# A change to a kernel

A Trainium2 kernel in Tile. Each change is traced through the code before it is run; then its result is given, and at the end why.

## The inputs

From the reference program:

~~~python
D_MODEL = 1024
BATCH = 1
SEQ = 512
DEPTH = 1
M_HEADS = 4
M_HEAD_DIM = 256
M_WIDTH = M_HEADS * M_HEAD_DIM
M_CHUNK = 64
CONV_WIDTH = 4
N_HEADS = 8
N_KV_GROUPS = 2
N_HPG = N_HEADS // N_KV_GROUPS
N_HEAD_DIM = 64
N_WIDTH = N_HEADS * N_HEAD_DIM
N_KV_WIDTH = N_KV_GROUPS * N_HEAD_DIM
CMP_BLOCK = 32
CMP_STRIDE = 16
CMP_HIDDEN = 128
SEL_BLOCK = 64
SEL_TOPK = 16
WINDOW = 512
Q_BLOCK = 128
ROPE_THETA = 500000.0
ROPE_DIM = N_HEAD_DIM // 4
NORM_EPS = 1e-6
NEG = -1e30
FORCE = 1e9
IN_SPLITS = (
    ("m_q", M_WIDTH), ("m_k", M_WIDTH), ("m_v", M_WIDTH), ("m_o", M_WIDTH), ("m_z", M_WIDTH),
    ("m_i", M_HEADS), ("m_f", M_HEADS),
    ("n_q", N_WIDTH), ("n_kc", N_KV_WIDTH), ("n_vc", N_KV_WIDTH),
    ("n_ks", N_KV_WIDTH), ("n_vs", N_KV_WIDTH), ("n_kw", N_KV_WIDTH), ("n_vw", N_KV_WIDTH),
    ("n_g", 3 * N_HEADS), ("n_z", N_WIDTH),
    ("g_a", D_MODEL), ("g_b", D_MODEL),
)
IN_WIDTH = sum(w for _, w in IN_SPLITS)
DN_HEAD_DIM = 128
CHUNK = 64
def setup_inputs(seed=0):
    out = dict(first_inputs(seed))
    for name, value in second_inputs(seed + 1).items():
        if name != "x":
            out[name + "_2"] = value
    return out
def setup_inputs(seed=0):
    import zlib
    import numpy as np
    out = dict(_drawn_inputs(seed))
    spreads = {}
    factors = {'norm_g': 2.865,
     'conv_q_b': 27.632,
     'conv_k_b': 34.373,
     'b_igate': 64.0,
     'mh_norm_g': 6.565,
     'cmp_pos_k': 8.0,
     'cmp_w1_k': 3.3,
     'cmp_w2_k': 3.124,
     'cmp_pos_v': 6.101,
     'b_nsa_gate': 8.0,
     'ada_b_2': 6.422,
     'norm_g_2': 3.548,
     'a_log_2': 2.925,
     'dn_norm_g_2': 8.0,
     'pool_scale_2': 3.86}
    for name, (base, spread) in spreads.items():
        noise = np.random.default_rng([zlib.crc32(name.encode()), seed]).standard_normal(out[name].shape)
        drawn = base * np.exp(spread * noise) if base else spread * noise
        out[name] = __import__('jax').numpy.asarray(drawn.astype(out[name].dtype))
    for name, factor in factors.items():
        out[name] = (out[name] * factor).astype(out[name].dtype)
    return out
~~~

## The kernel

This version passes the check below. Parts that the changes do not touch are left out, as marked.

~~~python
import math
from contextlib import ExitStack
import numpy as np
import concourse.bass as bass
import concourse.tile as tile
from concourse import mybir
F32 = mybir.dt.float32
F32R = mybir.dt.float32r
BF16 = mybir.dt.bfloat16
I32 = mybir.dt.int32
AF = mybir.ActivationFunctionType
OP = mybir.AluOpType
AX = mybir.AxisListType
PSUM = bass.MemoryType.PSUM
P = 128
T = 512
D = 1024
NT = T // P
KT = D // P
EPS = 1e-6
NEG = -1e30
FH = 2816
NH = FH // P
DIL = 7
def consts():
    i = np.arange(P)
    le = (i[:, None] <= i[None, :]).astype(np.float32)
    gt = (i[:, None] > i[None, :]).astype(np.float32)
    parts = [("ident", np.eye(P)), ("le", le), ("gt", gt),
             ("negl", np.where(i[None, :] > i[:, None], NEG, 0.0)),
             ("negt", np.where(i[:, None] > i[None, :], NEG, 0.0)),
             ("tri2", np.concatenate([i[:, None] < i[None, :], i[:, None] <= i[None, :]], 1))]
    lev = []
    for l in range(DIL):
        b = 1 << l
        same = (i[:, None] // (2 * b)) == (i[None, :] // (2 * b))
        low = same & ((i[:, None] // b) % 2 == 1) & ((i[None, :] // b) % 2 == 0)
        lev.append(low)
    parts.append(("lev", np.concatenate(lev, 1)))
    parts.append(("lev0t", lev[0].T))
    cm = np.zeros((P, NT, 32))
    rv = np.zeros((P, NT))
    for t in range(NT):
        tq = t * P + i
        n = np.arange(32)
        ok = (n[None, :] * 16 + 31 <= tq[:, None]) & (n[None, :] < 31)
        cm[:, t] = np.where(ok, 0.0, NEG)
        rv[:, t] = tq >= 31
    parts.append(("cmask", cm.reshape(P, -1)))
    parts.append(("crow", rv))
    pw = np.zeros((4, 16), np.float32)
    for g, w in enumerate((2, 4, 8, 16)):
        pw[g] = 1.0 / np.minimum(np.arange(1, 17, dtype=np.float32), np.float32(w))
    parts.append(("pinv", np.broadcast_to(pw.reshape(1, 64), (P, 64))))
    inv = np.power(np.float32(500000.0), -np.arange(8, dtype=np.float32) * np.float32(2.0 / 16))
    parts.append(("inv", np.broadcast_to(inv.reshape(1, 8), (P, 8))))
    off, o = {}, 0
    for n, a in parts:
        off[n] = (o, o + a.shape[1])
        o += a.shape[1]
    return off, np.ascontiguousarray(np.concatenate([np.asarray(a, np.float32) for _, a in parts], 1))
def col(v):
    v = np.asarray(v)
    return v.reshape(-1, P).T
def row(v):
    v = np.asarray(v).reshape(1, -1)
    return np.broadcast_to(v, (P, v.shape[1]))
def fm(w):
    w = np.asarray(w)
    k, n = w.shape
    return np.ascontiguousarray(
        w.reshape(k // P, P, n // P, P).transpose(2, 1, 0, 3).reshape(n // P, P, k))
def tm(w, width):
    w = np.asarray(w)
    k, n = w.shape
    return np.ascontiguousarray(
        w.reshape(k // P, P, n // width, width).transpose(2, 1, 0, 3).reshape(n // width, P, (k // P) * width))
COLS = {}
def prep(a):
# ... lines 80 to 85 left out
    at = 0
# ... lines 87 to 118 left out
    cols = [("norm_g", col(a["norm_g"][0])), ("final_norm_g", col(a["final_norm_g"])),
# ... lines 120 to 129 left out
            ("dng", col(a["dn_norm_g_2"][0])), ("psc", col(a["pool_scale_2"][0]))]
    at = 0
    for n, c in cols:
        COLS[n] = (at, at + c.shape[1])
        at += c.shape[1]
    r["cols"] = np.ascontiguousarray(np.concatenate([c for _, c in cols], 1))
    return r
class Group:
    def __init__(self, src, width, kts, xs, evac, token_major=False, pre=None, halves=False):
        self.src, self.width, self.kts, self.xs, self.evac = src, width, kts, xs, evac
        self.token_major, self.pre, self.halves = token_major, pre, halves
        n = 1024 // width
        self.pieces = [(k, min(n, kts - k)) for k in range(0, kts, n)]
class Call:
    def __init__(self, fn):
        self.fn = fn
        self.pieces = []
class Builder:
    def __init__(self, ctx, tc, A, out, coff, dbg=None):
        self.tc, self.nc, self.A, self.out, self.dbg = tc, tc.nc, A, out, dbg
        self.coff = coff
        pool = lambda n, b, **k: ctx.enter_context(tc.tile_pool(name=n, bufs=b, **k))
        self.cp = pool("consts", 1)
        self.sl = pool("slots", 73)
        self.wr = pool("wraw", 3)
        self.wp = pool("wsplit", 3)
        self.sm = pool("small", 4)
        self.dp = pool("dram", 1, space=bass.MemoryType.DRAM)
        self.pg = pool("pg", 4, space=PSUM)
        self.pb = pool("pb", 4, space=PSUM)
        self.side, self.bg = [], []
        self.hold = None
        self.flags = set()
        self.rate = 1
    def slot(self, name, n=512, dt=F32):
        return self.sl.tile([P, n], dt, tag="s", name=name)
    def bank(self, name):
        return self.pb.tile([P, 512], F32, tag="b", name=name)
    def small(self, n, name, bufs=None):
        return self.sm.tile([P, n], F32, tag=f"m{n}", name=name, bufs=bufs or (1 if n > 70 else 2 if n > 64 else 4))
    def const(self, n, name, dt=F32):
        return self.cp.tile([P, n], dt, name=name)
    def act(self, out, in_, f=AF.Copy, bias=0.0, scale=1.0, **k):
        return self.nc.scalar.activation(out, in_, f, bias=bias, scale=scale, **k)
    def tt(self, out, a, b, op, eng=None):
        return (eng or self.nc.vector).tensor_tensor(out, a, b, op)
    def ts(self, out, a, s1, s2, op0, op1=None, eng=None):
        return (eng or self.nc.vector).tensor_scalar(out, a, s1, s2, op0=op0, **({"op1": op1} if op1 is not None else {}))
    def stt(self, out, a, s, b, op0, op1, **k):
        return self.nc.vector.scalar_tensor_tensor(out, a, s, b, op0=op0, op1=op1, **k)
    def mm(self, out, lhsT, rhs, start=True, stop=True, **k):
        return self.nc.tensor.matmul(out, lhsT, rhs, start=start, stop=stop, **k)
    def tr(self, out, in_):
        return self.nc.tensor.transpose(out, in_, self.ident)
    def c(self, name, a=0, b=None):
        o, e = COLS[name]
        return self.cols[:, o + a:(e if b is None else o + b)]
    def k(self, name):
        o, e = self.coff[name]
        return self.cst[:, o:e]
    def pow(self, out, in_, n):
        self.nc.gpsimd.tensor_tensor(out, in_, self.mhalf[:, 0:n], OP.pow)
    def show(self, name, ap, n=None):
        if self.dbg is not None:
            self.dbg(self, name, ap)
    def side_step(self):
        done = 0
        for g in list(self.side):
            if done >= self.rate:
                break
# ... lines 200 to 212 left out
    def drain(self):
        while self.side:
            if not self.side_step():
                raise RuntimeError("side work waits for nothing")
    def wait(self, *names):
        while not all(n in self.flags for n in names):
            yield "w"
    def later(self, f, *a):
        if self.hold is None:
            f(*a)
        else:
            self.hold.append((f, a))
    def release(self):
        held, self.hold = self.hold, None
        for f, a in held:
            f(*a)
    def load(self, upto):
        while self.loaded < min(upto, len(self.todo)):
            g, k, n = self.todo[self.loaded]
            raw = self.wr.tile([P, 1024], F32, tag="wr", name="wr")
            w = n * g.width
            self.nc.sync.dma_start(raw[:, :w], g.src[:, k * g.width:k * g.width + w])
            self.raws[self.loaded] = raw
            self.loaded += 1
    def part(self, upto):
        while self.parted < min(upto, len(self.todo)):
# ... lines 239 to 243 left out
            hi = self.wp.tile([P, 1024], F32R, tag="wh", name="wh")
            lo = self.wp.tile([P, 1024], F32R, tag="wl", name="wl")
# ... lines 246 to 249 left out
    def run(self, plan, ahead_dma=3, ahead_split=2):
# ... lines 251 to 253 left out
        self.raws, self.parts = {}, {}
        i = 0
        for g in plan:
# ... lines 257 to 262 left out
            for k0, n in g.pieces:
# ... lines 264 to 267 left out
                if g.token_major:
                    for t in range(NT):
                        if k0 == 0:
                            ps[t] = self.pg.tile([P, 512], F32, tag="g", name="pg")
# ... lines 272 to 284 left out
                elif g.halves:
                    if k0 == 0:
                        ps = [self.pg.tile([P, 512], F32, tag="g", name="pg") for _ in range(2)]
# ... lines 288 to 300 left out
                else:
                    if k0 == 0:
                        ps[0] = self.pg.tile([P, 512], F32, tag="g", name="pg")
# ... lines 304 to 332 left out
        self.ident = self.k("ident")
# ... lines 334 to 341 left out
    def rows_to_bcast(self, cols4, name):
        b = self.bank(name)
        for t in range(NT):
            self.mm(b[:, t * P:(t + 1) * P], cols4[:, t:t + 1].to_broadcast([P, P]), self.ident)
        return b
    def colsum(self, sq, ps, c0):
        for t in range(NT):
            self.mm(ps[:, c0 + t:c0 + t + 1], sq[:, t * P:(t + 1) * P], self.ones[:, 0:1])
    def sq_add(self, name, x, scale=1.0):
        nc = self.nc
        acc = getattr(self, name, None)
        if acc is None:
            acc = self.slot(name)
            self.act(acc, x, AF.Square, scale=scale)
            setattr(self, name, acc)
        else:
            s = self.slot("sq")
            self.act(s, x, AF.Square, scale=scale)
            self.tt(acc, acc, s, OP.add, eng=nc.gpsimd)
    def rstd(self, ps, c0, name):
        v = self.small(NT, name + "v")
        self.ts(v, ps[:, c0:c0 + NT], 1.0 / D, EPS, OP.mult, OP.add)
        r = self.small(NT, name)
        self.pow(r, v, NT)
        return r
    def u_add(self, f, x, g, shift=None):
        hi, lo = self.slot("uh", 514, F32R), self.slot("ul", 514, F32R)
        self.act(hi[:, 0:512], x, AF.Copy, scale=g)
        self.stt(lo[:, 0:512], x, g, hi[:, 0:512].bitcast(F32), OP.mult, OP.subtract)
        if shift is not None:
            self.act(hi[:, 512:514], shift[0][:, f:f + 1].bitcast(F32).to_broadcast([P, 2]))
            self.nc.vector.tensor_copy(lo[:, 512:514], shift[1][:, f:f + 1].bitcast(F32).to_broadcast([P, 2]))
        self.u.append((hi, lo))
    def unorm(self, pa, pb):
        t = self.slot("un")
        self.tt(t[:, 0:256], pa[:, 0:256], self.rbc[:, 0:256], OP.mult)
        self.tt(t[:, 256:512], pb[:, 0:256], self.rbc[:, 256:512], OP.mult)
        sw = self.small(1, "sw")
        self.nc.vector.tensor_copy(sw, pb[:, 256:257])
        return t, sw
# ... lines 382 to 436 left out
    def start_norm(self, i):
        def f():
            self.hold = []
            self.rbc = None
            self.side.insert(0, self.norm(i))
        return Call(f)
    def until(self, *flags):
        def f():
            while not all(x in self.flags for x in flags):
                if not self.side_step():
                    raise RuntimeError(f"nothing brings {flags}")
        return Call(f)
    def free(self, *names):
        def f():
            for n in names:
                setattr(self, n, None)
        return Call(f)
    def split(self, src, name, scale=None):
        hi, lo = self.slot(name + "h", 512, F32R), self.slot(name + "l", 512, F32R)
        if scale is None:
            self.act(hi, src)
            self.tt(lo, src, hi.bitcast(F32), OP.subtract)
        else:
            self.act(hi, src, AF.Copy, scale=scale)
            self.stt(lo, src, scale, hi.bitcast(F32), OP.mult, OP.subtract)
        return hi, lo
    def conv(self, ps, w, b, out, add=None):
# ... lines 464 to 494 left out
        def load(i):
            if i < 144:
                ws[i] = self.slot("adaw")
                nc.sync.dma_start(ws[i], self.A["ada"][i // 2, :, i % 2 * 512:(i % 2 + 1) * 512])
# ... lines 499 to 528 left out
    def rope_tables(self):
# ... lines 530 to 556 left out
        self.cos, self.sin = res
    def rope(self, dst, src, t, shape):
        a, b = shape
        bc = lambda x: x[:, t, None, None, :].to_broadcast([P, a, b, 8])
# ... lines 561 to 570 left out
    def block1(self):
        nc = self.nc
        sides = self.side
        def begin():
            self.setup()
            self.u, self.nacc = [], None
            for kt in range(KT):
                self.u_add(kt, self.x[kt], self.c("norm_g", kt, kt + 1))
                self.sq_add("nacc", self.x[kt])
            self.rope_tables()
        xs = lambda: self.h
        W = self.A
# ... lines 583 to 585 left out
        def ev_nq(t, ps):
            q, qr = self.slot("nq"), self.slot("nqr")
            self.act(q, ps)
            v = lambda x: x.rearrange("p (a b d) -> p a b d", a=2, b=4)
            self.act(v(qr)[:, :, :, 16:64], v(ps)[:, :, :, 16:64])
            self.rope(v(qr), v(q), t, (2, 4))
            self.nq[t], self.nqr[t] = q, qr
            self.flags.add(("nq", t))
# ... lines 594 to 609 left out
        def ev_nz(t, ps):
            self.nzs[t] = self.slot("nzs")
            th = self.slot("nzt")
            self.act(th, ps, AF.Tanh, scale=0.5)
            self.stt(self.nzs[t], th, 1.0, ps, OP.add, OP.mult)
            self.flags.add(("nz", t))
        self.ct = {}
        def ev_c(j):
            def f(ps):
                s = self.slot("cT")
                self.act(s, ps)
                self.ct[j] = s
                self.flags.add(("c", j))
            return f
        self.mq, self.mk, self.mv = {}, {}, {}
        def ev_conv(dst, wn, bn, f):
            def g(ps):
                o = self.slot("mqk")
                self.conv(ps, self.c(wn, f * 4, f * 4 + 4), self.c(bn, f, f + 1), o)
                dst[f] = o
                self.flags.add((wn, f))
            return g
        def ev_v(h):
            def f(t, ps):
                if t % 2 == 0:
                    self.mv[h, t // 2] = self.slot("mv", 514).rearrange("p (t d) -> p t d", t=2)
                    nc.gpsimd.memset(self.mv[h, t // 2][:, :, 256:257], 1.0)
                r = self.rcol[:, t:t + 1] if h < 2 else 1.0
                self.act(self.mv[h, t // 2][:, t % 2, 0:256], ps[:, 0:256], AF.Copy, scale=r)
                if h == 0:
                    self.stt(self.gif[:, t * 8:t * 8 + 8], ps[:, 256:264], r, self.c("bif"), OP.mult, OP.add)
                    self.stt(self.gng[:, t * 24:t * 24 + 24], ps[:, 264:288], r, self.c("bng"), OP.mult, OP.add)
                self.flags.add(("v", h, t))
            return f
        self.to, self.oz = {}, {}
        def ev_o(h):
            def f(t, ps):
                if t % 2 == 0:
                    self.to[h, t // 2] = self.slot("to")
                self.act(self.to[h, t // 2][:, (t % 2) * 256:(t % 2) * 256 + 256], ps, AF.Tanh, scale=0.5)
            return f
        def ev_z(h):
            def f(t, ps):
                th = self.slot("tz", 256)
                self.act(th, ps, AF.Tanh, scale=0.5)
                self.stt(th, th, 1.0, ps, OP.add, OP.mult)
                o = self.to[h, t // 2][:, (t % 2) * 256:(t % 2) * 256 + 256]
                self.stt(o, o, 1.0, th, OP.add, OP.mult)
                self.flags.add(("oz", h, t))
            return f
        plan = []
        G = lambda *a, **k: plan.append(Group(*a, **k))
        start = lambda g: Call(lambda: sides.append(g()))
        def rate(n):
            plan.append(Call(lambda: setattr(self, "rate", n)))
# ... lines 665 to 693 left out
        def ev_g(key):
            def f(ps):
                s = self.slot("tg")
                self.act(s, ps, AF.Tanh, scale=0.5)
                self.tg[key] = s
            return f
        self.ma, self.mg = {}, {}
        def ev_ba(f):
            def g(ps):
                s = self.slot("ma")
                self.stt(s, self.tg.pop(("a", f)), 1.0, ps, OP.add, OP.mult)
                self.ma[f] = s
            return g
        def ev_bb(f):
            def g(ps):
                s = self.slot("mb")
                self.stt(s, self.tg.pop(("b", f)), 1.0, ps, OP.add, OP.mult)
                self.tt(s, s, self.ma.pop(f), OP.add)
                self.mg[f] = self.split(s, "mg")
            return g
# ... lines 714 to 725 left out
        def ada_done():
            while self.bg:
                self.side_step()
            self.u, self.nacc, self.nacc2, self.x = [], None, None, {}
        plan.append(Call(ada_done))
        def pre_out(f):
            def g():
                s = self.slot("xr")
                nc.scalar.dma_start(s, W["xt"][:, f])
                self.x[f] = s
            return g
        def ev_out(f):
            def g(ps):
                s = self.x[f]
                self.stt(s, ps, 0.5, s, OP.mult, OP.add)
                self.sq_add("nacc", s)
                self.u_add(f, s, self.A_[0][:, f:f + 1], self.SS[0])
                self.sq_add("nacc2", s, scale=self.c("final_norm_g", f, f + 1))
            return g
# ... lines 745 to 747 left out
    def compress(self):
        nc = self.nc
        self.vbd = []
        for j in range(2):
            yield from self.wait(("c", j))
            kk = self.slot("kk", 528)
            ev, od = self.slot("ce", 256), self.slot("co", 256)
# ... lines 755 to 811 left out
    def nsa(self):
        nc = self.nc
        yield from self.wait(("v", 0, 3))
        gt = self.small(96, "gt")
        self.act(gt, self.gng, AF.Tanh, scale=0.5)
        self.nsg = self.const(96, "nsg")
        self.ts(self.nsg, gt, 0.25, 0.25, OP.mult, OP.add)
        qT, qrT = {}, {}
        kT = [self.slot("kT") for _ in range(4)]
        for t in range(NT):
            yield from self.wait(("kv", t))
            ps = self.bank("kTp")
            for p in range(4):
# ... lines 825 to 829 left out
        for t in range(NT):
            yield from self.wait(("nq", t))
            for src, dst in ((self.nq, qT), (self.nqr, qrT)):
                ps = self.bank("qTp")
# ... lines 834 to 838 left out
                yield
        yield from self.wait("cmp")
        yn = {}
        gate = lambda t, j: self.nsg[:, t * 24 + j:t * 24 + 24:3]
# ... lines 843 to 881 left out
        qT = None
# ... lines 883 to 887 left out
        O, sums = {}, {}
        def st_a(t, ty, h0):
            n = nb[t]
            w = (t + 1) * P
# ... lines 892 to 907 left out
            pend[t, ty, h0] = pp
        def st_b(t, ty, h0):
            n = nb[t] * (t + 1)
            pp = pend.pop((t, ty, h0))
            ps = self.bank("sPT")
            for i in range(n):
                self.tr(ps[:, i * P:(i + 1) * P], pp[:, i * P:(i + 1) * P])
            pt = self.slot("sPT")
            nc.vector.tensor_copy(pt[:, :n * P], ps[:, :n * P])
            pend[t, ty, h0] = pt
        def st_c(t, ty, h0):
            pt = pend.pop((t, ty, h0))
            if h0 == 0:
# ... lines 921 to 945 left out
        self.show("yn", yn[1])
        yield from self.wait(("nz", 3))
        for t in range(NT):
            self.tt(yn[t], yn[t], self.nzs[t], OP.mult)
# ... lines 950 to 959 left out
    def mlstm_gates(self):
        nc = self.nc
        yield from self.wait(("v", 0, 3))
        v = self.gif.rearrange("p (t g h) -> p t g h", t=NT, g=2)
        li = self.const(16, "li")
# ... lines 965 to 989 left out
        ps = self.bank("gcol")
# ... lines 991 to 1005 left out
    def mlstm(self):
        nc = self.nc
        yield from self.wait("mgates")
        self.ya = []
        for h in range(4):
            yield from self.wait(("ckw", 2 * h + 1), ("v", h, 3))
            R = self.bank("mR")
            self.mm(R, self.ident[0:4, h:h + 1].to_broadcast([4, P]), self.rrow)
# ... lines 1014 to 1016 left out
            E = {}
# ... lines 1018 to 1049 left out
            E = None
# ... lines 1051 to 1061 left out
            self.stt(sc, sc, 0.25, rd, OP.mult, OP.mult)
            yield from self.wait(("oz", h, 3))
            for i in range(NT):
                o = hn[i // 2][:, (i % 2) * 256:(i % 2 + 1) * 256]
# ... lines 1066 to 1079 left out
    def ffn(self, j, i):
        def ev_in(f, up):
            def g(ps):
                if not up:
                    self.gp = ps
                    return
                th = self.slot("fth")
                self.act(th, self.gp, AF.Tanh, scale=0.5)
                self.stt(th, th, 1.0, self.gp, OP.add, OP.mult)
                s = self.slot("fa")
                self.tt(s, th, ps, OP.mult)
                self.gp = None
                self.act_[f] = self.split(s, "fa")
            return g
        def ev_u(f, up):
            def g(pa, pb):
                t, sw = self.unorm(pa, pb)
                if not up:
                    th, hs = self.slot("fth"), self.small(1, "hs")
                    self.ts(hs, sw, 0.5, None, OP.mult)
                    self.act(th, t, AF.Tanh, bias=hs, scale=0.5)
                    self.ts(t, t, sw, None, OP.add)
                    self.stt(th, th, 1.0, t, OP.add, OP.mult)
                    self.gp = th
                    return
                self.stt(t, t, sw, self.gp, OP.add, OP.mult)
                self.gp = None
                self.act_[f] = self.split(t, "fa")
            return g
        def ev_out(f):
            def g(ps):
                s = self.x[f]
                self.stt(s, ps, self.G_[i][:, f:f + 1], s, OP.mult, OP.add)
                self.sq_add("nacc", s)
                if i == 0:
                    self.u_add(f, s, self.A_[1][:, f:f + 1], self.SS[1])
            return g
        plan = []
        W = self.A
        def begin():
            self.act_ = {}
            self.rate = 1
# ... lines 1122 to 1133 left out
        def half():
            self.h = None
            self.u, self.nacc = [], None
# ... lines 1137 to 1141 left out
    def final(self):
        b = self.bank("n4")
        self.colsum(self.nacc, b, 0)
        r = self.rstd(b, 0, "r1")
        bc = self.rows_to_bcast(r, "r1b")
        for f in range(KT):
            s = self.slot("fin")
            self.stt(s, self.x[f], self.c("final_g2", f, f + 1), bc, OP.mult, OP.mult)
            (self.nc.sync if f % 2 else self.nc.scalar).dma_start(self.out[:, f], s)
    def mixer(self):
        nc = self.nc
        W = self.A
        plan = []
        sides = self.side
        xs = lambda: self.h
        G = lambda *a, **k: plan.append(Group(*a, **k))
# ... lines 1158 to 1160 left out
        self.junk = self.const(P, "junk")
        def ev_z(j):
            def f(t, ps):
                if j == 0:
                    self.zs[t] = [self.slot("zs"), self.slot("zs")]
                    nc.vector.tensor_copy(self.ba[:, t * 16:t * 16 + 16], ps[:, 0:16])
                    parts = [(16, 260, 0)]
                else:
                    parts = [(0, 260, j * 260 - 16)]
                th = self.slot("zt")[:, 0:260]
                self.act(th, ps, AF.Tanh, scale=0.5)
                c0, c1, at = parts[0]
                while c0 < c1:
                    n = min(c1 - c0, 512 - at % 512)
                    self.stt(self.zs[t][at // 512][:, at % 512:at % 512 + n], th[:, c0:c0 + n], 1.0,
                             ps[:, c0:c0 + n], OP.add, OP.mult)
                    c0, at = c0 + n, at + n
                if t == 3:
                    self.flags.add(("z", j))
            return f
        self.qkv = {}
        def ev_qkv(s, h):
            def f(ps, pb=None):
                o = self.slot("dqkv")
                i = s * 8 + h
                sw = None
                if pb is not None:
                    ps, sw = self.unorm(ps, pb)
                self.conv(ps, self.c("cw2", i * 4, i * 4 + 4), None, o, sw)
                self.qkv[s, h] = o
                self.flags.add(("qkv", s, h))
            return f
        self.xp = {}
        def ev_xp(g):
            def f(ps, pb=None):
                s = self.slot("xp", 528)
                nc.gpsimd.memset(s[:, 0:16], 0.0)
                if pb is None:
                    self.act(s[:, 16:], ps)
                else:
                    t, sw = self.unorm(ps, pb)
                    self.act(s[:, 16:], t, AF.Identity, bias=sw)
                self.pool_group(g, s)
            return f
        self.tg, self.mb, self.mg, self.pl = {}, {}, {}, {}
        def ev_g(key):
            def f(ps):
                s = self.slot("tg")
                self.act(s, ps, AF.Tanh, scale=0.5)
                self.tg[key] = s
            return f
        def ev_pp(f):
            def g(ps):
                s = self.slot("mb")
                self.stt(s, self.tg.pop(("p", f)), 1.0, ps, OP.add, OP.mult)
                self.mb[f] = s
            return g
        def ev_dp(f):
            def g(ps):
                s = self.slot("ma")
                self.stt(s, self.tg.pop(("d", f)), 1.0, ps, OP.add, OP.mult)
                self.tt(s, s, self.mb.pop(f), OP.add)
                self.mg[f] = self.split(s, "mg")
            return g
        def ev_out(f):
            def g(ps):
                s = self.x[f]
                self.stt(s, ps, self.G_[1][:, f:f + 1], s, OP.mult, OP.add)
                self.sq_add("nacc", s)
                self.u_add(f, s, self.A_[2][:, f:f + 1], self.SS[2])
            return g
        keep = self.dp.tile([P, KT, 512], F32, name="xkeep")
        def keep_x():
            for f in range(KT):
                nc.sync.dma_start(keep[:, f], self.x[f])
            self.x = {}
            yield
        self.keep_x = keep_x
        def pre_out(f):
            def g():
                self.x[f] = self.slot("xr")
                nc.sync.dma_start(self.x[f], keep[:, f])
            return g
        def load_pw():
            self.pw = self.slot("pw")
            nc.scalar.dma_start(self.pw, W["m_pw"])
        def rate(n):
            return Call(lambda: setattr(self, "rate", n))
        self.dn = {}
        plan.append(Call(load_pw))
        plan.append(rate(3))
        rest = [(W["m_x"][g], P, KT, xs, ev_xp(g)) for g in range(4)]
        for f in range(KT):
            rest.append((W["m_g"][f], P, KT, xs, ev_g(("p", f))))
            rest.append((W["m_pp"][f], P, 4, lambda: self.pl, ev_pp(f)))
        rest += [(W["m_g"][8 + f], P, KT, xs, ev_g(("d", f))) for f in range(KT)]
        us = lambda: self.u
        plan.append(self.start_norm(1))
        for h in range(8):
            for s in (1, 0, 2):
                if h == 0:
                    G(W["m_qkv"][s * 8], P, KT, us, ev_qkv(s, 0), halves=True)
                else:
                    G(W["m_qkv"][s * 8 + h], P, KT, xs, ev_qkv(s, h))
            if h == 0:
                for g in range(2):
                    w = rest.pop(0)
                    G(w[0], P, KT, us, w[4], halves=True)
                plan.append(self.until(("h", 1)))
                plan.append(self.free("u", "rbc"))
                plan.append(start(self.delta_gates))
                G(W["m_z"][0], 260, KT, xs, ev_z(0), True)
            plan.append(Call(lambda h=h: sides.append(self.delta(h))))
            if h < 3:
                G(W["m_z"][h + 1], 260, KT, xs, ev_z(h + 1), True)
            n = 0 if h == 0 else 2 if h < 2 else 3
            for _ in range(n):
                G(*rest.pop(0))
        for r in rest:
            G(*r)
        plan.append(Call(self.drain))
        def free_h():
            self.h = None
            self.u, self.nacc = [], None
        plan.append(Call(free_h))
        for f in range(KT):
            G(W["m_dp"][f], P, KT, lambda: self.dn, ev_dp(f))
        for f in range(KT):
            G(W["m_o"][f], P, KT, lambda: self.mg, ev_out(f), pre=pre_out(f))
        return plan
    def pool_group(self, g, s):
# ... lines 1292 to 1294 left out
        ta = self.slot("xq", 528)
        nc.gpsimd.memset(ta[:, 0:16], 0.0)
        self.tt(ta[:, 16:528], s[:, 16:528], s[:, 15:527], OP.add)
        cur = ta
        d = 2
        while d < w:
            nx = self.slot("xq", 528)
            nc.gpsimd.memset(nx[:, 0:16], 0.0)
            self.tt(nx[:, 16:528], cur[:, 16:528], cur[:, 16 - d:528 - d], OP.add)
            cur = nx
            d *= 2
        o = self.slot("pooled")
        self.stt(o, cur[:, 16:528], 1.0 / w, x, OP.mult, OP.subtract)
        k0, _ = self.coff["pinv"]
        self.tt(o[:, 0:16], cur[:, 16:32], self.cst[:, k0 + g * 16:k0 + g * 16 + 16], OP.mult)
        self.tt(o[:, 0:16], o[:, 0:16], x[:, 0:16], OP.subtract)
        def side():
            yield
            ps = self.bank("ppw")
            self.mm(ps, self.pw[:, g * P:(g + 1) * P], o)
            self.pl[g] = self.split(ps, "pl", scale=self.c("psc", g, g + 1))
            yield
        self.side.append(side())
    def delta_gates(self):
        nc = self.nc
        yield from self.wait(("z", 0))
        v = self.ba.rearrange("p (t s h) -> p t s h", t=NT, s=2)
        v3 = lambda x: x.rearrange("p (t h) -> p t h", t=NT)
        self.beta = self.const(32, "beta")
        th = self.small(32, "bth")
        self.act(v3(th), v[:, :, 0], AF.Tanh, scale=0.5)
        self.ts(self.beta, th, 0.5, 0.5, OP.mult, OP.add)
        u, e, g = self.small(32, "du"), self.small(32, "de"), self.const(32, "dg")
        self.tt(v3(u), v[:, :, 1], self.c("dtb")[:, None, :].to_broadcast([P, NT, 8]), OP.add)
        self.stt(e, u, -1.0, u, OP.mult, OP.max)
        self.act(e, e, AF.Exp, scale=-1.0)
        al = self.small(8, "al")
        self.act(al, self.c("alog"), AF.Exp)
        self.act(e, e, AF.Ln, bias=1.0)
        self.stt(e, u, 0.0, e, OP.max, OP.add)
        self.stt(v3(g), v3(e), -1.0, al[:, None, :].to_broadcast([P, NT, 8]), OP.mult, OP.mult)
        self.dg = g
        yield
        ps = self.bank("dgp")
        self.mm(ps[:, 0:32], self.k("le"), g)
        self.mm(ps[:, 32:64], self.k("gt"), g)
        self.mm(ps[:, 64:96], self.ones, g)
        self.dexp = self.const(96, "dexp")
        self.act(self.dexp, ps[:, 0:96], AF.Exp)
        self.negc = self.const(32, "negc")
        self.ts(self.negc, self.dexp[:, 0:32], -1.0, None, OP.mult)
        self.flags.add("dg")
        yield
    def delta(self, h):
        nc = self.nc
        C = NT
        yield from self.wait("dg", ("qkv", 0, h), ("qkv", 1, h), ("qkv", 2, h))
        kT, qT, vT = self.qkv.pop((1, h)), self.qkv.pop((0, h)), self.qkv.pop((2, h))
        hc = lambda t, c: t[:, c * 8 + h:c * 8 + h + 1]
        cs = lambda c: slice(c * P, (c + 1) * P)
        v4 = lambda t: t.rearrange("p (c i) -> p c i", c=C)
        gm = self.slot("dgm")
        for c in range(C):
            self.ts(gm[:, cs(c)], self.k("gt"), hc(self.dg, c), 0.0, OP.mult, OP.add, eng=nc.gpsimd)
        ssq = self.small(8, "dssq")
        junk = self.junk
        pk = self.bank("dkt")
        for c in range(C):
            self.tr(pk[:, cs(c)], kT[:, cs(c)])
        kt = self.slot("dkt")
        nc.vector.tensor_copy(kt, pk)
        pq = self.bank("dqt")
        for c in range(C):
            self.tr(pq[:, cs(c)], qT[:, cs(c)])
        for c in range(C):
            self.act(junk, pk[:, cs(c)], AF.Square, accum_out=ssq[:, c:c + 1])
            self.act(junk, pq[:, cs(c)], AF.Square, accum_out=ssq[:, 4 + c:5 + c])
        self.ts(ssq, ssq, 4e-6, None, OP.add)
        rn = self.small(8, "drn")
        self.pow(rn, ssq, 8)
        yield
        pd = self.bank("dD")
        for c in range(C):
            self.mm(pd[:, cs(c)], gm[:, cs(c)], self.k("le"))
        dt = self.slot("ddt")
        self.act(dt, pd, AF.Exp)
        dm = [self.slot("ddm") for _ in range(2)]
        tri = self.k("tri2")[:, None, :].to_broadcast([P, 2, 2 * P]).rearrange("p c (s i) -> p c s i", s=2)
        for i in range(2):
            self.tt(dm[i].rearrange("p (c s i) -> p c s i", c=2, s=2),
                    v4(dt)[:, 2 * i:2 * i + 2, None, :].to_broadcast([P, 2, 2, P]), tri, OP.mult)
        s4, w4, kd4 = self.small(4, "ds4"), self.small(4, "dw4"), self.small(4, "dkd4")
        bt = self.beta.rearrange("p (c h) -> p c h", c=C)[:, :, h]
        de = self.dexp.rearrange("p (s c h) -> p s c h", s=3, c=C)
        self.tt(s4, rn[:, 0:4], rn[:, 0:4], OP.mult)
        self.tt(s4, s4, bt, OP.mult)
        self.stt(w4, rn[:, 0:4], 0.5, ssq[:, 0:4], OP.mult, OP.mult)
        self.tt(kd4, s4, de[:, 1, :, h], OP.mult)
        kd = self.slot("dkd")
        for c in range(C):
            self.ts(kd[:, cs(c)], kt[:, cs(c)], kd4[:, c:c + 1], 0.0, OP.mult, OP.add, eng=nc.gpsimd)
        pv = self.bank("dvt")
        for c in range(C):
            self.tr(pv[:, cs(c)], vT[:, cs(c)])
        vr = self.slot("dvr")
        for c in range(C):
            self.act(vr[:, cs(c)], pv[:, cs(c)], AF.Copy, scale=w4[:, c:c + 1])
        yield
        bq = dm
        for i in range(2):
            ps = self.bank("dgq")
            for c in (2 * i, 2 * i + 1):
                o = (c - 2 * i) * 256
                self.mm(ps[:, o:o + P], kT[:, cs(c)], kT[:, cs(c)])
                self.mm(ps[:, o + P:o + 2 * P], kT[:, cs(c)], qT[:, cs(c)])
            for c in (2 * i, 2 * i + 1):
                o = (c - 2 * i) * 256
                self.stt(bq[i][:, o:o + 256], ps[:, o:o + 256], s4[:, c:c + 1], dm[i][:, o:o + 256],
                         OP.mult, OP.mult)
        yield
        B = lambda c: bq[c // 2][:, (c % 2) * 256:(c % 2) * 256 + P]
        QK = lambda c: bq[c // 2][:, (c % 2) * 256 + P:(c % 2) * 256 + 2 * P]
        lo, _ = self.coff["lev"]
        lev = lambda l: self.cst[:, lo + l * P:lo + (l + 1) * P]
        tu = [self.slot("dtu") for _ in range(2)]
        w4v = lambda t: t.rearrange("p (c s i) -> p c s i", c=2, s=2)
        Tm = lambda c: tu[c // 2][:, (c % 2) * 256:(c % 2) * 256 + P]
        Um = lambda c: tu[c // 2][:, (c % 2) * 256 + P:(c % 2) * 256 + 2 * P]
        ps = self.bank("di0")
        for c in range(C):
            self.tr(ps[:, cs(c)], B(c))
        bc2 = lambda a: a[:, None, :].to_broadcast([P, 2, P])
        for i in range(2):
            self.tt(w4v(tu[i])[:, :, 0], ps[:, i * 256:(i + 1) * 256].rearrange("p (c i) -> p c i", c=2),
                    bc2(lev(0)), OP.mult)
            self.tt(w4v(tu[i])[:, :, 1], w4v(bq[i])[:, :, 0], bc2(self.k("lev0t")), OP.mult)
            self.tt(w4v(tu[i]), self.ident[:, None, None, :].to_broadcast([P, 2, 2, P]), w4v(tu[i]), OP.subtract)
        yield
        for l in range(1, DIL):
            ps = self.bank("diq")
            for c in range(C):
                self.mm(ps[:, cs(c)], B(c), Tm(c))
            q = self.slot("diq")
            self.tt(v4(q), v4(ps), lev(l)[:, None, :].to_broadcast([P, C, P]), OP.mult)
            yield
            if l < DIL - 1:
                for i in range(2):
                    ps = self.bank("diu")
                    for c in (2 * i, 2 * i + 1):
                        o = (c - 2 * i) * 256
                        self.mm(ps[:, o:o + P], Um(c), q[:, cs(c)])
                        self.mm(ps[:, o + P:o + 2 * P], q[:, cs(c)], Um(c))
                    self.tt(tu[i], tu[i], ps, OP.subtract)
            else:
                ps = self.bank("diu")
                for c in range(C):
                    self.mm(ps[:, cs(c)], q[:, cs(c)], Um(c))
                for i in range(2):
                    self.tt(w4v(tu[i])[:, :, 1], w4v(tu[i])[:, :, 1],
                            ps[:, i * 256:(i + 1) * 256].rearrange("p (c i) -> p c i", c=2), OP.subtract)
            yield
        S = None
        ws = self.slot("dws")
        ot = self.slot("dot")
        oss = self.small(4, "doss")
        gl = lambda c: self.dexp[:, 64 + c * 8 + h:64 + c * 8 + h + 1]
        for c in range(C):
            if S is not None:
                ps = self.bank("dks")
                self.mm(ps[:, 0:P], kT[:, cs(c)], S)
                self.mm(ps[:, P:2 * P], qT[:, cs(c)], S)
                X = ws[:, 0:P]
                self.stt(X, ps[:, 0:P], hc(self.negc, c), vr[:, cs(c)], OP.mult, OP.add)
                o1 = ws[:, P:2 * P]
                self.act(o1, ps[:, P:2 * P], AF.Copy, scale=hc(self.dexp, c))
                yield
            else:
                X = vr[:, cs(c)]
            ps = self.bank("dy")
            self.mm(ps[:, 0:P], Um(c), X)
            y = ws[:, 2 * P:3 * P]
            self.act(y, ps[:, 0:P])
            yield
            ps = self.bank("dso")
            if c < C - 1:
                self.mm(ps[:, 0:P], kd[:, cs(c)], y)
            self.mm(ps[:, P:2 * P], QK(c), y)
            if c < C - 1:
                Sn = ws[:, 3 * P:4 * P]
                if S is None:
                    nc.vector.tensor_copy(Sn, ps[:, 0:P])
                else:
                    self.stt(Sn, S, gl(c), ps[:, 0:P], OP.mult, OP.add)
            if S is None:
                self.act(ot[:, cs(c)], ps[:, P:2 * P])
            else:
                self.tt(ot[:, cs(c)], o1, ps[:, P:2 * P], OP.add)
            self.act(junk, ot[:, cs(c)], AF.Square, accum_out=oss[:, c:c + 1])
            S = Sn
# ... lines 1494 to 1503 left out
        need = 1 + (h * P + P - 1 - 244) // 260 if h * P + P > 244 else 0
        yield from self.wait(("z", need))
        for c in range(C):
            z = self.zs[c][h // 4][:, (h % 4) * P:(h % 4 + 1) * P]
            self.stt(ot[:, cs(c)], ot[:, cs(c)], b[:, c:c + 1], z, OP.mult, OP.mult)
        yield
        ps = self.bank("doT")
# ... lines 1511 to 1514 left out
    def build(self):
        self.run(self.block1() + self.ffn(1, 0) + self.mixer() + self.ffn(2, 2))
        self.final()
def kernel(**inputs):
# ... lines 1519 to 1524 left out
    A = {}
    dram = {}
    for n, a in arrays.items():
        dram[f"in_{n}"] = a
        A[n] = nc.dram_tensor(f"in_{n}", a.shape, mybir.dt.from_np(a.dtype), kind="ExternalInput").ap()
    out = nc.dram_tensor("out_0", (P, KT, T), F32, kind="ExternalOutput").ap()
# ... lines 1531 to 1537 left out
~~~

## The check

Each version is built for the chip and then run in the instruction-level simulator with its race detector on. The run must end, and the outputs must be finite and agree with the reference within bounds. A version can fail by a data race, a semaphore race, a deadlock, NaN or inf, wrong values, a read of memory that it has not written, or a refusal by the build. The simulator fills memory that was never written with NaN and refuses most reads of bytes that still belong to an earlier tile. Tile gives a tile its slot at its first write; tiles of one tag take their slots in the order in which the code first writes them, while other ready work may be reordered; a deadlock over slots is found when the kernel is built.

## Change 1, to the kernel above

~~~diff
--- before.py
+++ after.py
@@ -21,7 +21,9 @@
 NEG = -1e30
 FH = 2816
 NH = FH // P
-DIL = 7
+SOLVE_POOL = False
+NSLOT = 70
+REST = (0, 0, 0, 0, 0, 0, 0, 0)
 def consts():
     i = np.arange(P)
     le = (i[:, None] <= i[None, :]).astype(np.float32)
@@ -31,13 +33,11 @@
              ("negt", np.where(i[:, None] > i[None, :], NEG, 0.0)),
              ("tri2", np.concatenate([i[:, None] < i[None, :], i[:, None] <= i[None, :]], 1))]
     lev = []
-    for l in range(DIL):
-        b = 1 << l
+    for b in (32, 64):
         same = (i[:, None] // (2 * b)) == (i[None, :] // (2 * b))
         low = same & ((i[:, None] // b) % 2 == 1) & ((i[None, :] // b) % 2 == 0)
         lev.append(low)
     parts.append(("lev", np.concatenate(lev, 1)))
-    parts.append(("lev0t", lev[0].T))
     cm = np.zeros((P, NT, 32))
     rv = np.zeros((P, NT))
     for t in range(NT):
@@ -150,7 +150,8 @@
         self.coff = coff
         pool = lambda n, b, **k: ctx.enter_context(tc.tile_pool(name=n, bufs=b, **k))
         self.cp = pool("consts", 1)
-        self.sl = pool("slots", 73)
+        self.sl = pool("slots", NSLOT)
+        self.sv = pool("solve", 1)
         self.wr = pool("wraw", 3)
         self.wp = pool("wsplit", 3)
         self.sm = pool("small", 4)
@@ -1236,6 +1237,10 @@
             self.x = {}
             yield
         self.keep_x = keep_x
+        self.dst = {}
+        self.bdr = self.dp.tile([8, NT, P, P], F32, name="bdr")
+        self.udr = self.dp.tile([2, 64, 32, 32], F32, name="udr")
+        self.tdr = self.dp.tile([2, 64, 32, 32], F32, name="tdr")
         def pre_out(f):
             def g():
                 self.x[f] = self.slot("xr")
@@ -1271,10 +1276,12 @@
                 plan.append(start(self.delta_gates))
                 G(W["m_z"][0], 260, KT, xs, ev_z(0), True)
             plan.append(Call(lambda h=h: sides.append(self.delta(h))))
-            if h < 3:
-                G(W["m_z"][h + 1], 260, KT, xs, ev_z(h + 1), True)
-            n = 0 if h == 0 else 2 if h < 2 else 3
-            for _ in range(n):
+            if h % 4 == 3:
+                plan.append(Call(lambda h=h: self.bg.append(self.delta_solve(h - 3))))
+                plan.append(Call(lambda h=h: sides.extend(self.delta_out(h - 3 + i) for i in range(4))))
+            if h in (3, 4, 5):
+                G(W["m_z"][h - 2], 260, KT, xs, ev_z(h - 2), True)
+            for _ in range(REST[h]):
                 G(*rest.pop(0))
         for r in rest:
             G(*r)
@@ -1314,7 +1321,7 @@
             self.mm(ps, self.pw[:, g * P:(g + 1) * P], o)
             self.pl[g] = self.split(ps, "pl", scale=self.c("psc", g, g + 1))
             yield
-        self.side.append(side())
+        self.side.insert(0, side())
     def delta_gates(self):
         nc = self.nc
         yield from self.wait(("z", 0))
@@ -1412,47 +1419,83 @@
                 self.stt(bq[i][:, o:o + 256], ps[:, o:o + 256], s4[:, c:c + 1], dm[i][:, o:o + 256],
                          OP.mult, OP.mult)
         yield
+        for i in range(2):
+            nc.sync.dma_start(self.bdr[h, 2 * i:2 * i + 2].rearrange("c j i -> j c i"),
+                              bq[i].rearrange("p (c s i) -> p c s i", c=2, s=2)[:, :, 0])
+        self.dst[h] = kT, qT, vr, kd, bq, rn
+        self.flags.add(("B", h))
+        yield
+    def delta_solve(self, h0):
+        nc = self.nc
+        e = nc.gpsimd if SOLVE_POOL else nc.vector
+        yield from self.wait(*(("B", h0 + i) for i in range(4)))
+        d = self.sv.tile([64, 1024], F32, tag="sd", name="sd")
+        u = self.sv.tile([64, 1024], F32, tag="su", name="su")
+        b = self.bdr[h0:h0 + 4].rearrange("h c j i -> (h c) j i")
+        v = lambda x: x.rearrange("p (a b) -> p a b", a=32)
+        for m in range(4):
+            s = slice(m * 32, m * 32 + 32)
+            nc.sync.dma_start(v(d)[m * 16:m * 16 + 16], b[:, s, s])
+        nc.gpsimd.memset(u, 0.0)
+        nc.gpsimd.memset(u[:, 0:1024:33], 1.0)
+        yield
+        du, uu = v(d), v(u)
+        for j in range(31):
+            n = 31 - j
+            t = self.sm.tile([64, 256], F32, tag="svt", name="svt", bufs=2)
+            t = t[:, :(j + 1) * n].rearrange("p (a b) -> p a b", a=j + 1)
+            o = uu[:, 0:j + 1, j + 1:32]
+            self.tt(t, du[:, j:j + 1, j + 1:32].to_broadcast([64, j + 1, n]),
+                    uu[:, 0:j + 1, j:j + 1].to_broadcast([64, j + 1, n]), OP.mult, eng=e)
+            self.tt(o, o, t, OP.subtract, eng=e)
+            if j % 2:
+                yield
+        nc.sync.dma_start(self.udr[h0 // 4], uu)
+        self.act(du, uu.rearrange("p a b -> p b a"))
+        yield
+        nc.sync.dma_start(self.tdr[h0 // 4], du)
+        self.flags.add(("solved", h0 // 4))
+        yield
+    def delta_out(self, h):
+        nc = self.nc
+        C = NT
+        yield from self.wait(("solved", h // 4))
+        kT, qT, vr, kd, bq, rn = self.dst.pop(h)
+        junk = self.junk
+        hc = lambda t, c: t[:, c * 8 + h:c * 8 + h + 1]
+        cs = lambda c: slice(c * P, (c + 1) * P)
+        v4 = lambda t: t.rearrange("p (c i) -> p c i", c=C)
         B = lambda c: bq[c // 2][:, (c % 2) * 256:(c % 2) * 256 + P]
         QK = lambda c: bq[c // 2][:, (c % 2) * 256 + P:(c % 2) * 256 + 2 * P]
+        um, tm_ = self.slot("dum"), self.slot("dtm")
+        for o, src in ((tm_, self.tdr), (um, self.udr)):
+            nc.gpsimd.memset(o, 0.0)
+            for m in range(4):
+                s = slice(m * 32, m * 32 + 32)
+                at = m * 16 + h % 4 * 4
+                nc.sync.dma_start(v4(o)[s, :, s], src[h // 4, at:at + 4].rearrange("c a b -> a c b"))
         lo, _ = self.coff["lev"]
         lev = lambda l: self.cst[:, lo + l * P:lo + (l + 1) * P]
-        tu = [self.slot("dtu") for _ in range(2)]
-        w4v = lambda t: t.rearrange("p (c s i) -> p c s i", c=2, s=2)
-        Tm = lambda c: tu[c // 2][:, (c % 2) * 256:(c % 2) * 256 + P]
-        Um = lambda c: tu[c // 2][:, (c % 2) * 256 + P:(c % 2) * 256 + 2 * P]
-        ps = self.bank("di0")
-        for c in range(C):
-            self.tr(ps[:, cs(c)], B(c))
-        bc2 = lambda a: a[:, None, :].to_broadcast([P, 2, P])
-        for i in range(2):
-            self.tt(w4v(tu[i])[:, :, 0], ps[:, i * 256:(i + 1) * 256].rearrange("p (c i) -> p c i", c=2),
-                    bc2(lev(0)), OP.mult)
-            self.tt(w4v(tu[i])[:, :, 1], w4v(bq[i])[:, :, 0], bc2(self.k("lev0t")), OP.mult)
-            self.tt(w4v(tu[i]), self.ident[:, None, None, :].to_broadcast([P, 2, 2, P]), w4v(tu[i]), OP.subtract)
-        yield
-        for l in range(1, DIL):
+        yield
+        for l in range(2):
             ps = self.bank("diq")
             for c in range(C):
-                self.mm(ps[:, cs(c)], B(c), Tm(c))
+                self.mm(ps[:, cs(c)], B(c), tm_[:, cs(c)])
             q = self.slot("diq")
             self.tt(v4(q), v4(ps), lev(l)[:, None, :].to_broadcast([P, C, P]), OP.mult)
             yield
-            if l < DIL - 1:
-                for i in range(2):
-                    ps = self.bank("diu")
-                    for c in (2 * i, 2 * i + 1):
-                        o = (c - 2 * i) * 256
-                        self.mm(ps[:, o:o + P], Um(c), q[:, cs(c)])
-                        self.mm(ps[:, o + P:o + 2 * P], q[:, cs(c)], Um(c))
-                    self.tt(tu[i], tu[i], ps, OP.subtract)
-            else:
-                ps = self.bank("diu")
+            if l == 0:
+                pt = self.bank("dit")
                 for c in range(C):
-                    self.mm(ps[:, cs(c)], q[:, cs(c)], Um(c))
-                for i in range(2):
-                    self.tt(w4v(tu[i])[:, :, 1], w4v(tu[i])[:, :, 1],
-                            ps[:, i * 256:(i + 1) * 256].rearrange("p (c i) -> p c i", c=2), OP.subtract)
-            yield
+                    self.mm(pt[:, cs(c)], um[:, cs(c)], q[:, cs(c)])
+            ps = self.bank("diu")
+            for c in range(C):
+                self.mm(ps[:, cs(c)], q[:, cs(c)], um[:, cs(c)])
+            if l == 0:
+                self.tt(tm_, tm_, pt, OP.subtract)
+            self.tt(um, um, ps, OP.subtract)
+            yield
+        Um = lambda c: um[:, cs(c)]
         S = None
         ws = self.slot("dws")
         ot = self.slot("dot")
~~~

### Trace

1. The diff, hunk by hunk.
 - Constants: `DIL` goes; `NSLOT = 70`, `SOLVE_POOL = False` and `REST` of eight zeros arrive.
 - `consts`: `lev` keeps two masks, b = 32 and 64; `lev0t` goes.
 - `__init__`: pool `slots` drops from 73 to 70; new pool `solve`, bufs 1.
 - `mixer`: `self.dst`, and DRAM tiles `bdr` [8,4,128,128], `udr` and `tdr` [2,64,32,32].
 - Plan: `delta_solve(h-3)` goes to `bg` and four `delta_out` go to `sides` at h = 3 and 7; `m_z` groups 1..3 move to h = 3, 4, 5; `REST[h]` groups are issued per head.
 - `pool_group`: the side is inserted at the front.
 - `delta`: it ends by sending B to `bdr` and storing `kT, qT, vr, kd, bq, rn` in `self.dst[h]`.
 - `delta_solve`: tiles `sd`, `su`, `svt`; 31 elimination trips; DMAs to `udr` and `tdr`.
 - `delta_out`: slots `dum`, `dtm`, two levels, then the old chunk scan.

2. Space. Slot tiles are at most 528 fp32 = 2112 bytes, so three fewer give back 6336. `lev` loses five masks and `lev0t` one: 6 x 512 = 3072. `sd` and `su` add 2 x 4096 = 8192 and `svt` adds 2 x 1024 = 2048. The net is 10240 - 9408 = +832 bytes per partition. The full total cannot be formed from the printed lines, and the growth is small.

3. Is the elimination right? B is strictly upper (`i[:, None] < i[None, :]`), and U must satisfy U + UB = I. Trip j subtracts `d[j, k] * U[a, j]` from U[a, k] for k > j and a <= j.
 - j = 0: shapes 1 x 31.
 - j = 15: 16 x 16 = 256, exactly the `svt` width.
 - j = 30: 31 x 1.
 Column j is final when trip j reads it. `u[:, 0:1024:33]` has 32 elements, the diagonal. Every operand starts at partition 0 in SBUF, so the Trainium skill's hazard on VectorE inputs from different quadrants does not arise. This closes.

4. Do the DRAM indices agree? `b` is `(h c) j i`, 16 rows for four heads. Block m lands in partitions m*16..m*16+15, so head h, chunk c is at m*16 + (h%4)*4 + c. `delta_out` reads `at = m * 16 + h % 4 * 4`, four entries. For h = 6, m = 3, `at` = 56, rows 56..59 of 64. The destination `v4(o)[s, :, s]` is 32 partitions x 4 x 32, and the source `a c b` has the same shape. Partitions are stepped only in dim 0. The memset precedes the diagonal DMAs on the same tile, which Tile orders. This closes.

5. Do two levels complete the inverse? Level 0 forms q = mask(BᵀT) with 32-blocks; `pt` = UᵀQ = TQ is subtracted from T, and `ps` = qᵀU is subtracted from U. Both matmul sets read `um` before its update. Level 1 uses 64-blocks and updates only U, which is all that `Um` later reads. The algebra matches the old loop. This closes.

6. Does anything bring `("z", need)`? z1 to z3 are now issued at h = 3, 4, 5. For h = 3, `need` = 1 + (384+127-244)//260 = 2, brought at h = 4. For h = 7, `need` = 1 + (896+127-244)//260 = 3, brought at h = 5. These waits are Python generators whose steps resume later. This closes as far as the printed lines go.

7. Which small tiles does the longer life in `dst` touch? `rn = self.small(8, "drn")` and `ssq = self.small(8, "dssq")` both take tag `m8`, whose count is `1 if n > 70 else 2 if n > 64 else 4`, so 4. `al` in `delta_gates` is `m8` too, but its last reader is the write of `g`, before flag `dg`.
 First writes come in this order, as `ssq` and `rn` of a head precede the first yield after its gate wait:
 - Head 0: `ssq0`, `rn0`; two slots. `ssq0` is last read by `w4`, then free.
 - Head 1: `ssq1`, `rn1`; live at `rn1`: rn0, ssq1, rn1, three.
 - Head 2: live: rn0, rn1, ssq2, rn2, four.
 - Head 3: `ssq3` takes the slot of `ssq2` after `w4` of head 2. Live: rn0, rn1, rn2, ssq3, four. `rn3` needs a fifth.

8. Can `ssq3` leave before `rn3` is written? No: `self.pow(rn, ssq, 8)` reads it to write `rn3`, and `w4` reads `ssq[:, 0:4]` together with `rn[:, 0:4]` later.

9. Can rn0, rn1 or rn2 leave? Inside `delta` only columns 0:4 of `rn` are read, for `s4` and `w4`. Columns 4:8 hold the q norms (`accum_out=ssq[:, 4 + c:5 + c]`), and q is applied unnormalised in the printed lines. `delta_out` unpacks `rn` from `self.dst.pop(h)`, and its remaining use can only be where `b` is made for the output scaling, within lines 1494 to 1503, which are left out. Nothing else in the printed code consumes the q norm, and the tuple would carry `rn` to no purpose otherwise. So the last reader of rn0..rn2 sits at the tail of `delta_out(0..2)`.

10. What does that reader need? `ot` comes from Um, which comes from `um`, filled from `udr`, written by `delta_solve(0)`. That waits for B of all four heads: `yield from self.wait(*(("B", h0 + i) for i in range(4)))`, and its load of `sd` reads `bdr[0:4]`. Head 3's part of `bdr` comes from `bq`, scaled by `s4`, computed from `rn3`. The cycle is: rn3 needs a slot from rn0..rn2; their release needs the output tail; that needs the solve; the solve needs bq of head 3; that needs rn3. Even if the unseen `b` lines reads `rn` without `ot`, tiles of one tag are first written in code order. A read of rn0 alone could in principle be scheduled early, but if it first-writes a tile of `oss`'s tag `m4`, that write queues behind the first write of `oss`, which needs `ot`.

11. Does the old code escape this? There `rn` died at the end of its own head, and no head's end waited for a later head's B, so the cycle of step 10 could not close.

12. The slot pool, briefly. With h 16, `zs` 8, `pw` 1 and `dst` 6 x 4 = 24, 49 are held at the first solve. A second set of 24 would make 73 against 70 if no head had finished. `side_step` is partly left out, so this stays possible and not shown.

13. Weighing. The arithmetic, DRAM indexing and space close. The four `m8` slots against three held `rn` tiles, `ssq3` and `rn3` give a cycle on every schedule, provided the left-out tail reads `rn`, which the printed code strongly implies. It is met while the build allocates slots, before any value exists. The slot pool is a weaker second candidate of the same kind. The forecast is a deadlock found at build.

Verdict before the run: it deadlocks (chance of passing: 6 in 100).

### Result

The version deadlocked.

~~~text
DeadlockException: Deadlock detected!
Tile su_12723 (needed by I-12728, InstMemset from kernel.py::1439) is waiting for a slot of tag 'su' (without tag= or offset=, a tile's tag is its name) of pool 'solve' (bufs=1); all of that tag's slots are held by su_10857.
Tile drn_10743 (needed by I-10744, InstTensorTensor from kernel.py::192) is waiting for a slot of tag 'm8' of pool 'small' (bufs=4); all of that tag's slots are held by drn_10115, drn_10322, drn_10529, dssq_10721.
Tile pg_10924 (needed by I-10925, InstMatmult from kernel.py::182) is waiting for a slot of tag 'g' of pool 'pg' (bufs=4); all of that tag's slots are held by pg_10696, pg_10706, pg_10745, pg_10755.
Tile wh_10973 (needed by I-10975, InstActivation from kernel.py::174) is waiting for a slot of tag 'wh' (without tag= or offset=, a tile's tag is its name) of pool 'wsplit' (bufs=3); all of that tag's slots are held by wh_10798, wh_10864, wh_10918.
Tile wr_10977 (needed by I-10978, InstDMACopy from kernel.py::235) is waiting for a slot of tag 'wr' (without tag= or offset=, a tile's tag is its name) of pool 'wraw' (bufs=3); all of that tag's slots are held by wr_10802, wr_10868, wr_10922.
If the tiles on a line above must be live at the same time, raise bufs= for their tag or give some of them another tag.
  line 1574, in kernel: with tile.TileContext(nc) as tc:
~~~

## Trying a fix

Step 10 found this fault. In the message's `m8` line, `drn_10743` finds all four slots held by `drn_10115`, `drn_10322`, `drn_10529` and `dssq_10721`. `drn` needs its own tag with eight slots, one per head in `self.dst`; `doss` shares the slip, on `m4`.

~~~diff
--- before.py
+++ after.py
@@ -1378,5 +1378,5 @@
             self.act(junk, pq[:, cs(c)], AF.Square, accum_out=ssq[:, 4 + c:5 + c])
         self.ts(ssq, ssq, 4e-6, None, OP.add)
-        rn = self.small(8, "drn")
+        rn = self.sm.tile([P, 8], F32, tag="drn", name="drn", bufs=8)
         self.pow(rn, ssq, 8)
         yield
@@ -1500,5 +1500,5 @@
         ws = self.slot("dws")
         ot = self.slot("dot")
-        oss = self.small(4, "doss")
+        oss = self.sm.tile([P, 4], F32, tag="doss", name="doss", bufs=4)
         gl = lambda c: self.dexp[:, 64 + c * 8 + h:64 + c * 8 + h + 1]
         for c in range(C):
~~~

Eight `drn` slots hold every head's tile, so no `pow` waits for an output tail, and four `doss` slots cover one batch of `delta_out` without taking `m4`. The data cost is 256 + 64 bytes per partition before padding. The open risk is the pool of 70 slots: `h`, `zs` and `pw` hold 25, a second `dst` set 24, and finished heads likely 8, which leaves 13 for the `pl`, `mb` and `tg` tiles of `rest` and for temporaries. Chance of passing: 56 in 100.

The patched version passed the check.

The pass confirms that separate `drn` slots cure the fault for the check, with no part of the change given up; the patched version was not run on a chip. The pass shows that eight slots are enough, not that `drn` "needs" eight or its own tag: no smaller count was run, and the message also offers a larger `bufs` for `m8`. The `doss` hunk was not tested alone. That it "shares the slip" is not shown by the message or by the pass. The 8 slots for finished heads rested on left-out lines.

## Why change 1 failed

A tag's `bufs` must cover all its tiles that are live at once; the message itself asks for a larger `bufs` or another tag in that case. In the passing kernel `rn` belonged to one `delta`, which had no wait for a later head's B, so the cycle of step 10 could not close.

On a chip. The build stops while the instructions are being ordered, so no program exists and nothing reaches a chip.

The trace in hindsight. Steps 7 to 10 decided it.

Step 9 overstates one point: the use of `rn` "can only be" within lines 1494 to 1503. Lines 1511 to 1514 are left out too, so the place was inferred. The held `drn` tiles fit a late reader, but do not show where it stands.

The other counts recompute: +832 bytes, 16 x 16 = 256, `need` 2 and 3, rows 56..59.

The 49 and 73 of step 12 add up, but their list is wrong. It omits the four `pl` slots that the two pool groups issued at h = 0 keep until the `m_pp` groups. It also counts all eight `zs` at the first solve, although `zs[t][1]` is first written by `m_z[2]`, issued at h = 4. With two full sets of 24 the sum would be 77.

The slot-pool doubt of step 12 rested on the partly left-out `side_step`. The patched version leaves `NSLOT` at 70 and passes, so that doubt is settled for this order. The pass also supports the algebra and indexing of steps 3 to 6.

To carry over. When a change splits a per-head routine and carries its tiles across a wait for all heads of a group, count every kept tile by tag, small ones included. Compare kept tiles plus the next head's own tiles of that tag with its `bufs`.
